# A change to a kernel

A Trainium2 kernel in raw Bass. Each change is traced through the code before it is run; then its result is given, and at the end why.

## The inputs

From the reference program:

~~~python
D_MODEL = 1024
BATCH = 1
SEQ = 256
DEPTH = 1
CHUNK = 64
MIX_WIDTH = D_MODEL
ATT_WIDTH = D_MODEL // 2
HD = 64
N_Q = ATT_WIDTH // HD
N_KV = 2
GROUP = N_Q // N_KV
ML_WIDTH = MIX_WIDTH - ATT_WIDTH
ML_H = 4
ML_D = ML_WIDTH // ML_H
CONV_W = 4
ROPE_THETA = 10000.0
ATT_Q_W = N_Q * HD
ATT_KV_W = N_KV * HD
IN_SIZES = (ATT_Q_W, ATT_KV_W, ATT_KV_W, ML_WIDTH, ML_WIDTH, ML_WIDTH, ML_WIDTH, ML_H, ML_H)
IN_WIDTH = ATT_Q_W + 2 * ATT_KV_W + 4 * ML_WIDTH + 2 * ML_H
N_MEM = 256
MEM_HEADS = 4
MEM_HD = D_MODEL // MEM_HEADS
N_EXPERTS = 32
TOP_K = 4
D_FF = D_MODEL
SWIGLU_LIMIT = 7.0
SWIGLU_ALPHA = 1.702
MOE_BLOCK = 256
DEEPNORM_ALPHA = (2.0 * DEPTH) ** 0.25
DEEPNORM_BETA = (8.0 * DEPTH) ** -0.25
LN_EPS = 1e-5
kernel_name = 'hybrid_swa_mlstm_moe_encoder_layer'
_drawn_inputs = setup_inputs
def setup_inputs(seed: int = 0) -> dict:
    key = jax.random.key(seed)
    ks = iter(jax.random.split(key, 32))
    nrm = lambda shape: jax.random.normal(next(ks), shape, jnp.float32)
    L = DEPTH
    beta = DEEPNORM_BETA
    col_scale = np.concatenate([
        np.ones(ATT_Q_W + ATT_KV_W), np.full(ATT_KV_W, beta),
        np.ones(2 * ML_WIDTH), np.full(ML_WIDTH, beta), np.ones(ML_WIDTH + 2 * ML_H)]).astype(np.float32)
    return {
        'x': nrm((BATCH, SEQ, D_MODEL)),
        'mem': nrm((BATCH, N_MEM, D_MODEL)),
        'w_in': nrm((L, D_MODEL, IN_WIDTH)) * (D_MODEL ** -0.5) * jnp.asarray(col_scale),
        'conv_w': nrm((L, CONV_W, 2 * ML_WIDTH)) * (CONV_W ** -0.5),
        'conv_b': 0.02 * nrm((L, 2 * ML_WIDTH)),
        'attn_sinks': 0.5 * nrm((L, N_Q)),
        'b_igate': 0.1 * nrm((L, ML_H)),
        'b_fgate': jnp.linspace(3.0, 6.0, ML_H)[None, :] + 0.1 * nrm((L, ML_H)),
        'mlstm_norm_w': 1.0 + 0.02 * nrm((L, ML_WIDTH)),
        'w_out': nrm((L, MIX_WIDTH, D_MODEL)) * (MIX_WIDTH ** -0.5) * beta,
        'ln1_g': 1.0 + 0.02 * nrm((L, D_MODEL)),
        'ln1_b': 0.02 * nrm((L, D_MODEL)),
        'w_cq': nrm((L, D_MODEL, D_MODEL)) * (D_MODEL ** -0.5),
        'w_ck': nrm((L, D_MODEL, D_MODEL)) * (D_MODEL ** -0.5),
        'w_cv': nrm((L, D_MODEL, D_MODEL)) * (D_MODEL ** -0.5) * beta,
        'w_co': nrm((L, D_MODEL, D_MODEL)) * (D_MODEL ** -0.5) * beta,
        'ln2_g': 1.0 + 0.02 * nrm((L, D_MODEL)),
        'ln2_b': 0.02 * nrm((L, D_MODEL)),
        'w_router': nrm((L, D_MODEL, N_EXPERTS)) * (D_MODEL ** -0.5),
        'b_router': 0.01 * nrm((L, N_EXPERTS)),
        'w_gu': nrm((L, N_EXPERTS, D_MODEL, 2 * D_FF)) * (D_MODEL ** -0.5) * beta,
        'b_gu': 0.02 * nrm((L, N_EXPERTS, 2 * D_FF)),
        'w_down': nrm((L, N_EXPERTS, D_FF, D_MODEL)) * (D_FF ** -0.5) * beta,
        'b_down': 0.02 * nrm((L, N_EXPERTS, D_MODEL)),
        'ln3_g': 1.0 + 0.02 * nrm((L, D_MODEL)),
        'ln3_b': 0.02 * nrm((L, D_MODEL)),
    }
def setup_inputs(seed=0):
    import zlib
    import numpy as np
    out = dict(_drawn_inputs(seed))
    spreads = {}
    factors = {'conv_b': 8.0,
     'attn_sinks': 56.068,
     'b_igate': 64.0,
     'mlstm_norm_w': 23.522,
     'b_router': 7.414,
     'b_gu': 8.0,
     'b_down': 6.277,
     'ln3_g': 8.03,
     'ln3_b': 7.986}
    for name, (base, spread) in spreads.items():
        noise = np.random.default_rng([zlib.crc32(name.encode()), seed]).standard_normal(out[name].shape)
        drawn = base * np.exp(spread * noise) if base else spread * noise
        out[name] = __import__('jax').numpy.asarray(drawn.astype(out[name].dtype))
    for name, factor in factors.items():
        out[name] = (out[name] * factor).astype(out[name].dtype)
    return out
~~~

## The kernel

This version passes the check below. Parts that the changes do not touch are left out, as marked.

~~~python
from contextlib import ExitStack
import concourse.bass as bass
from concourse import mybir
F32 = mybir.dt.float32
BF16 = mybir.dt.bfloat16
I32 = mybir.dt.int32
U32 = mybir.dt.uint32
ALU = mybir.AluOpType
ACT = mybir.ActivationFunctionType
AX_X = mybir.AxisListType.X
P = 128
D = 1024
SEQ = 256
TT = SEQ // P
KT = D // P
CHUNK = 64
NCHUNK = SEQ // CHUNK
HD = 64
N_Q = 8
N_KV = 2
GROUP = N_Q // N_KV
# ... lines 22 to 27 left out
N_EXP = 32
TOP_K = 4
# ... lines 30 to 35 left out
C_AQ, C_AK, C_MQ, C_MK, C_MV, C_MO, C_GATE = 0, 512, 768, 1280, 1792, 2304, 2816
# ... lines 37 to 40 left out
SLOTS = 32
GROUPS = P // SLOTS
Q = D // GROUPS
# ... lines 44 to 47 left out
SLOT = 4096
# ... lines 49 to 60 stand in the diff
L_STRICT = L_W
ROWS = 3 * 8
L_EVEN = L_STRICT + P
def front_slot(piece):
    n = PIECES.index(piece)
    return n % FRONT_SLOTS, n // FRONT_SLOTS + (n % FRONT_SLOTS > 0)
def layer_program(nc, x, xT, memT, w_kv, w_mq, w_in, conv_p, early, early_par, late, w_out, ln_p, ln2_cols, w_cq, w_ck, w_cv, w_co,
                  w_router, b_router, w_gu, b_gu, w_down, b_down, out):
    with ExitStack() as ctx:
        def sb(name, shape, dt=F32):
            return ctx.enter_context(nc.sbuf_tensor(name, shape, dt))
        def sem(name):
            return ctx.enter_context(nc.semaphore(name))
        ring = sb("ring", [P, RING * SLOT])
        res = sb("res", [P, TT, D])
        late_c = sb("late_c", [P, L_W])
        route_c = sb("route_c", [P, 4 * P])
        brow = sb("brow", [P, N_EXP])
        convp = sb("convp", [P, 8, CONV_W + 1])
# ... lines 80 to 86 stand in the diff
        half = SLOT // 2
        S6, S7, S8, S9, S10, S11 = (slot_words(i) for i in range(6, 12))
        memV = S8[:, 0:half].rearrange("p (t n) -> p t n", t=2)
        ebuf = S8[:, half:SLOT]
        memK = S9[:, 0:half].rearrange("p (k t) -> p k t", k=KT)
        memT_sb = S9[:, half:SLOT].rearrange("p (k t) -> p k t", k=KT)
# ... lines 93 to 95 left out
        tT = xk
        lnp = S11[:, half:SLOT]
# ... lines 98 to 127 left out
        ident = late_c[:, L_ID:L_ID + P]
        scaled_ident = late_c[:, L_AID:L_AID + P]
        first_sel = late_c[:, L_SEL:L_SEL + 1]
        ones, strict = route_c[:, 0:P], route_c[:, P:2 * P]
        router_w = route_c[:, 2 * P:4 * P].rearrange("p (k e) -> p k e", k=KT)
        bdown3 = route_c[:, 0:4 * P].bitcast(BF16)
        iota = late_c[:, L_IOTA:L_IOTA + SLOTS]
        key_row = late_c[:, L_KEYROW:L_KEYROW + N_EXP]
        rank_at = late_c[:, L_RANK:L_RANK + N_EXP]
# ... lines 137 to 142 stand in the diff
        xg_second = sm[:, 0:256].rearrange("p (b g s) -> p b g s", b=2, g=GROUPS)
        xrows = wk[:, 256:256 + Q]
        eq = wk[:, 512:768].rearrange("p (t k s) -> p t k s", t=TT, k=TOP_K)
        hot = wk[:, 768:832].rearrange("p (t s) -> p t s", t=TT)
# ... lines 147 to 154 left out
        bdown_raw, bdown_rest = S9[:, 0:D], S8[:, 0:D]
        bias_w = wk[:, 0:256].rearrange("p (k e) -> p k e", k=KT)
# ... lines 157 to 163 stand in the diff
        scatT = wk[:, 2688:2944]
# ... lines 165 to 175 left out
        first, last = wk[:, 2960:2961], wk[:, 2961:2962]
# ... lines 177 to 180 left out
        logits = wk[:, 3296:3360].rearrange("p (t e) -> p t e", t=TT)
        top8 = wk[:, 3104:3120].rearrange("p (t k) -> p t k", t=TT)
        idx8 = wk[:, 3120:3136].bitcast(U32).rearrange("p (t k) -> p t k", t=TT)
        eg = wk[:, 3144:3152].rearrange("p (t k) -> p t k", t=TT)
        rmax = wk[:, 3152:3154]
        rsum = wk[:, 3154:3156]
# ... lines 187 to 196 stand in the diff
        gln = sm[:, 24:32].rearrange("p (t h) -> p t h", t=TT)
        logf = sm[:, 32:40].rearrange("p (t h) -> p t h", t=TT)
# ... lines 199 to 212 left out
        lag = sm[:, 244:248].rearrange("p (t s) -> p t s", t=TT)
        lrs = sm[:, 248:250]
        cmax = sm[:, 250:258]
        csum = sm[:, 258:266]
        lnt = sm[:, 266:282]
# ... lines 218 to 226 stand in the diff
        conv_landed, bgu_landed = sem("conv_landed"), sem("bgu_landed")
        router_landed, bdown_landed = sem("router_landed"), sem("bdown_landed")
        ln_landed = [sem(f"ln{i}_landed") for i in range(1, 4)]
# ... lines 230 to 241 left out
        var_ready, lnlog_ready, normed = sem("var_ready"), sem("lnlog_ready"), sem("normed")
# ... lines 243 to 245 left out
        rmax_ready, rexp_ready, sel_ready, rank_ready = sem("rmax_ready"), sem("rexp_ready"), sem("sel_ready"), sem("rank_ready")
        tables_ready = sem("tables_ready")
# ... lines 248 to 257 stand in the diff
        hot_ready, hotg_ready, gath_done, xg_ready = sem("hot_ready"), sem("hotg_ready"), sem("gath_done"), sem("xg_ready")
        gcl_ready, sgm_ready, act_ready = sem("gcl_ready"), sem("sgm_ready"), sem("act_ready")
        scT_done, scT_ready, aT_done, aT_ready = sem("scT_done"), sem("scT_ready"), sem("aT_done"), sem("aT_ready")
# ... lines 261 to 266 left out
        weighted, spread_ready, scale_ready, shifted = sem("weighted"), sem("spread_ready"), sem("scale_ready"), sem("shifted")
        def columns(w, c0, n):
            return w[:, c0:c0 + n].rearrange("(k p) n -> p k n", p=P)
        def slot_view(s, n):
            return slot_words(s)[:, 0:KT * n].rearrange("p (k n) -> p k n", k=KT)
# ... lines 272 to 275 left out
                SOURCE[f"{nm}{i}"] = (w, 512 * i, 512)
# ... lines 277 to 286 stand in the diff
        def unit_banks(u):
            p_ = PAIR_COUNT[u][0]
            return psum[2 * p_], psum[2 * p_ + 1]
# ... lines 290 to 297 stand in the diff
                wait_unit(eng, "co_t1" if piece == "co1" else piece)
        def wait_taken(eng, u):
            eng.wait_ge(taken[u], TAKEN_BEFORE[u] + TAKES[u])
        block = ctx.enter_context(nc.Block())
        @block.sync
        def _(sp):
# ... lines 304 to 308 left out
            def load_piece(n, piece):
# ... lines 310 to 313 left out
                sp.dma_start(slot_view(s, width), columns(w, c0, width)).then_inc(slot_landed[s], 16)
            for n, piece in enumerate(PIECES):
# ... lines 316 to 324 left out
                if n == 3:
                    sp.dma_start(memT_sb, memT.rearrange("(k p) t -> p k t", p=P)).then_inc(memT_landed, 16)
            def load_piece_of_expert(e, c):
                src = w_gu[e, c // 2] if c < 4 else w_down[e]
                landed = unit_landed[e * UNITS_PER_EXPERT + c // 2] if c % 2 else slot_landed[chunk_slot(e, c)]
                sp.dma_start(slot_words(chunk_slot(e, c)), src[:, (c % 2) * SLOT:(c % 2) * SLOT + SLOT]).then_inc(landed, 16)
            def load_unit(e, u, i):
                at = UNIT_SLOT[u * UNITS_PER_EXPERT + i] * SLOT
                src = w_gu[bass.ds(e, 1), i].rearrange("o p n -> (o p) n") if i < 2 else w_down[bass.ds(e, 1)].rearrange("o p n -> (o p) n")
                sp.dma_start(ring[:, at:at + 2 * SLOT], src).then_inc(unit_landed[u * UNITS_PER_EXPERT + i], 16)
            for n in range(UNROLL * EXP_CHUNKS):
# ... lines 336 to 339 left out
                if n < RING:
# ... lines 341 to 351 stand in the diff
                        wait_unit(sp, "logit")
                        sp.wait_ge(x2_ready, 1)
                        sp.wait_ge(high_ready, 1)
                load_piece_of_expert(e, c)
            def load_last_pieces(e, i, used):
# ... lines 357 to 360 left out
                sp.dma_start(slot_words(at), src[:, 0:SLOT]).then_inc(slot_landed[at], 16)
# ... lines 362 to 364 left out
                if i < 2:
                    sp.dma_start(slot_words(at + 1), src[:, SLOT:2 * SLOT]).then_inc(done, 16)
                else:
                    sp.dma_start(slot_words(at + 1)[:, 0:half], src[:, SLOT:SLOT + half]).then_inc(half_landed, 16)
# ... lines 369 to 415 left out
        def _(pool):
            steps_done = [0]
            def link(ins):
                steps_done[0] += 1
                ins.then_inc(pool_step, 1)
                pool.wait_ge(pool_step, steps_done[0])
# ... lines 422 to 438 left out
            link(nc.gpsimd.tensor_tensor(bdown_rest, bdown_raw, bdown_parts, ALU.subtract))
            nc.gpsimd.tensor_copy(bdown_parts[N_EXP:2 * N_EXP, :], bdown_rest[N_EXP:2 * N_EXP, :])
# ... lines 441 to 454 stand in the diff
            nc.gpsimd.tensor_copy(bdown3, bdown_parts).then_inc(bdown_moved, 1)
        @block.tensor
        def _(pe):
            mm = nc.tensor.matmul
            def open_unit(u):
                i = UNITS.index(u)
                if i > 1:
                    wait_taken(pe, UNITS[i - 2])
                return unit_banks(u)
            def close_unit(u, ins):
                ins.then_inc(pair_ready[PAIR_COUNT[u][0]], 1)
            def landed(piece):
                s, n = front_slot(piece)
                pe.wait_ge(slot_landed[s], 16 * n)
                return slot_view(s, SOURCE[piece][2])
# ... lines 470 to 489 left out
            def project(u, lhs, order=range(KT), late=None, between=None):
                banks = open_unit(u)
                w = landed(u)
                for t in range(TT):
                    for n, k in enumerate(order):
                        if between and t == 1 and n == 5:
                            between()
                        if late and t == 0 and n == KT // 2:
                            wait_taken(pe, late)
                        ins = mm(banks[t][:], lhs[:, k, t * P:(t + 1) * P], w[:, k, :], start=n == 0, stop=n == KT - 1)
                close_unit(u, ins)
# ... lines 501 to 552 left out
            pe.wait_ge(memT_landed, 16)
# ... lines 554 to 556 left out
            for t in range(TT):
                for h in range(N_Q):
                    g = h // GROUP
                    for par in range(2):
                        c = 2 * t + par
                        o = psum[4 + 2 * t + h // 4][64 * par:64 * par + 64, (h % 4) * P:(h % 4) * P + P]
                        r = 64 * g
# ... lines 564 to 574 stand in the diff
                    ins = nc.tensor.transpose(psum[4 + 2 * t + h // 4][:, (h % 4) * P:(h % 4) * P + P], prob[:, t, h, :], ident)
# ... lines 576 to 591 left out
            close_unit("pv", ins)
# ... lines 593 to 599 stand in the diff
                for k in range(KT):
                    ins = nc.tensor.transpose(b[k // 4][:, (k % 4) * P:(k % 4) * P + P], res[:, t, k * P:(k + 1) * P], ident)
# ... lines 602 to 604 left out
            wait_taken(pe, "x1T0")
            wait_taken(pe, "x1T1")
            project_T("cq0", tT)
            project_T("cq1", tT)
            for h in range(MEM_H):
# ... lines 610 to 612 left out
                for t in range(TT):
                    for k in range(2):
# ... lines 615 to 633 stand in the diff
                    m = 4 * i + q
                    pe.wait_ge(cpT_read, m // 2 + 1)
                    for k in range(2):
                        ins = mm(b[q // 2][:, (q % 2) * 256:(q % 2) * 256 + 256], memV[:, k, m * P:(m + 1) * P], cPT[:, k, m // 2, :],
                                 start=k == 0, stop=k == 1)
# ... lines 639 to 646 stand in the diff
                return ins
            def transpose_half(t, i, bank):
                for k in range(4 * i, 4 * i + 4):
                    ins = nc.tensor.transpose(bank[:, (k % 4) * P:(k % 4) * P + P], res[:, t, k * P:(k + 1) * P], ident)
                return ins
# ... lines 652 to 663 stand in the diff
            def add_rows(t, d):
                mm(psum[2 * t + d][:], scaled_ident, res[:, t, d * 512:(d + 1) * 512], start=False, stop=False, skip_group_check=True)
            banks = open_unit("co_t0")
            out_projection(0, 0, banks[0])
            close_unit("co_t0", out_projection(0, 1, banks[1]))
            banks = open_unit("co_t1")
            out_projection(1, 0, banks[0]).then_inc(co_half, 1)
# ... lines 671 to 721 stand in the diff
                    ins = nc.tensor.transpose(psum[5][:, b * P:(b + 1) * P], xrows.rearrange("p (q b) -> p b q", b=2)[:, b, :], ident)
                ins.then_inc(xgT_done, 1)
            def scatter(end=False):
                for t in range(TT):
                    for d in range(2):
                        r = slice(64 * d, 64 * d + 64)
                        ins = mm(psum[2 * t + d][:], scatT[r, t * P:(t + 1) * P], ysb[r, :], start=False, stop=end,
                                 skip_group_check=True)
# ... lines 730 to 739 stand in the diff
                return cols.rearrange("p (h n) -> p h n", h=2)[:, :, Q * g:Q * g + Q]
# ... lines 741 to 934 left out
        def _(act_e):
            steps_done = [0]
            af = nc.scalar.activation
            def link(ins):
                steps_done[0] += 1
                ins.then_inc(act_step, 1)
                act_e.wait_ge(act_step, steps_done[0])
# ... lines 942 to 996 left out
            wait_taken(act_e, "aq")
            for d, o in SWAP:
                af(qrot[d:d + 32], aqT[o:o + 32], ACT.Copy).then_inc(qrot_ready, 1)
            act_e.wait_ge(bdown_split, 1)
            take_T("ck0", memK[:, 0:4])
            for t in range(TT):
                act_e.wait_ge(sco_ready, t + 1)
                for i in range(2):
                    af(prob[:, t, 4 * i:4 * i + 4, :], psum[4 + 2 * t + i][:].rearrange("p (h k) -> p h k", h=4), ACT.Copy,
                       scale=float(HD) ** -0.5).then_inc(sco_read, 1)
            act_e.wait_ge(hvar_ready, 1)
            link(af(lnt[:, 0:8], hag[:, :, 1], ACT.Ln, bias=epsc))
            af(hrs, lnt[:, 0:8], ACT.Exp, scale=-0.5).then_inc(hln_ready, 1)
            for t in range(TT):
                act_e.wait_ge(pmax_ready, t + 1)
# ... lines 1012 to 1030 stand in the diff
                af(lrs[:, t:t + 1], lnt[:, 8 + t:9 + t], ACT.Exp, scale=-0.5).then_inc(lnlog_ready, 1)
            def take_transposed(u, t, halves):
                wait_unit(act_e, u)
                for i in halves:
# ... lines 1035 to 1041 stand in the diff
            act_e.dma_start(lnp, ln_p[1:2].to_broadcast([P, 2 * D])).then_inc(ln_landed[1], 16)
            take_T("cq0", cqT[:, 0:4])
            take_T("cq1", cqT[:, 4:8])
            for h in range(MEM_H):
                act_e.wait_ge(cmax_ready, h + 1)
                for t in range(TT):
# ... lines 1048 to 1054 stand in the diff
            take_T("oT0", tT[:, 0:4])
# ... lines 1056 to 1073 stand in the diff
            af(xrows, psum[6][:, 0:Q], ACT.Copy).then_inc(xrows_ready, 1)
            act_e.wait_ge(xgT_done, 1)
            af(wk[:, 0:2 * P], psum[5][:, 0:2 * P], ACT.Copy).then_inc(xg_ready, 1)
            act_e.wait_ge(rmax_ready, 1)
            for t in range(TT):
                af(eg[:, t, :], top8[:, t, 0:TOP_K], ACT.Exp, bias=rmax[:, t:t + 1], accum_out=rsum[:, t:t + 1]).then_inc(rexp_ready, 1)
# ... lines 1080 to 1083 left out
            def sigmoid(j):
                act_e.wait_ge(gcl_ready, j + 1)
                af(sgm, gcl, ACT.Sigmoid, scale=SWIGLU_ALPHA).then_inc(sgm_ready, 1)
            def gates(j):
                act_e.wait_ge(scT_done, j + 1)
                af(scatT, psum[7][:, 0:SEQ], ACT.Copy).then_inc(scT_ready, 1)
# ... lines 1090 to 1134 left out
        def _(dve):
            steps_done = [0]
            v = nc.vector
            def link(ins):
                steps_done[0] += 1
                ins.then_inc(dve_step, 1)
                dve.wait_ge(dve_step, steps_done[0])
            def bc(ap, shape):
                return ap.to_broadcast(shape)
            dve.wait_ge(par_landed, 16)
            wait_unit(dve, "akav")
            link(v.tensor_tensor(gi, unit_banks("akav")[1][:, 0:TT * VG].rearrange("p (t g) -> p t g", t=TT)[:, :, P:VG],
                                 bc(bgate.rearrange("p (o g) -> p o g", o=1), [P, TT, 8]), ALU.add))
# ... lines 1148 to 1150 left out
            v.tensor_copy(akT[:, CHUNK:], unit_banks("akav")[0][:, 0:SEQ]).then_inc(taken["akav"], 1)
# ... lines 1152 to 1289 left out
                v.tensor_copy(tT[:, 4 + 2 * i:6 + 2 * i, :], unit_banks("hmT")[i][:].rearrange("p (m t) -> p m t", m=2)).then_inc(taken["hmT"], 1)
# ... lines 1291 to 1331 left out
            v.reduce_sum(router_sums[:, N_EXP:2 * N_EXP], bias_w.rearrange("p k e -> p e k"), AX_X).then_inc(router_scaled, 1)
# ... lines 1333 to 1338 left out
            for h in range(MEM_H):
                dve.wait_ge(cexp_ready, TT * (h + 1))
# ... lines 1341 to 1374 stand in the diff
            for i in range(2):
# ... lines 1376 to 1382 stand in the diff
            half_statistics(1, 0)
            wait_unit(dve, "x2T0")
# ... lines 1385 to 1415 stand in the diff
            v.tensor_copy(npass_i[0:1, 0:1], npass_first[0:1, 0:1]).then_inc(order_ready, 1)
# ... lines 1417 to 1530 left out
            def link(ins):
                tail[0] += 1
                ins.then_inc(tail_step, 1)
                dve.wait_ge(tail_step, tail[0])
# ... lines 1535 to 1598 left out
    aq = w_in[0][:, :C_AK].reshape(D, N_KV, GROUP, HD).transpose(0, 2, 1, 3).reshape(D, C_AK)
# ... lines 1600 to 1620 left out
~~~

## The check

Each version is built for the chip and then run in the instruction-level simulator with its race detector on. The run must end, and the outputs must be finite and agree with the reference within bounds. A version can fail by a data race, a semaphore race, a deadlock, NaN or inf, wrong values, a read of memory that it has not written, or a refusal by the build. The simulator fills memory that was never written with NaN and refuses most reads of bytes that still belong to an earlier tile. The race detector takes semaphore waits and drains, with what follows from them, as order. Queue order serves between TensorE's matmuls and transposes, except in the row-tile case below; on another engine it does not order a compute instruction's write after an earlier compute instruction's read, whatever the distance. It also counts as data races, when nothing orders them, two engines on one PSUM bank and 32-partition quadrant, reads included; two matmuls from different row tiles of one tiling mode into one bank and quadrant; and two Pool instructions in which different Q7 cores both read or both write the same 16 partitions, the cores being counted from each operand's start partition. A wait on an engine's compute instruction covers its earlier compute instructions. Most reads of SBUF or PSUM bytes last written under another tensor's name are refused, padding included.

## Change 1, to the kernel above

~~~diff
--- before.py
+++ after.py
@@ -49,12 +49,12 @@
 RING = 12
 FRONT_SLOTS = 6
 PIECES = ["akav", "mq", "mk", "mo", "mv", "aq", "ck0", "ck1", "cv1", "wo0", "wo1", "cv0", "cq0", "cq1", "co0", "co1"]
-LATE_PIECE, LATE_AT = "co0", 6
+LATE_PIECE, LATE_AT = "co0", 1
 RANK_AT = [0, 1] + [2 + i for i in (21, 11, 10, 12, 16, 3, 23, 5, 18, 8, 19, 26, 13, 27, 6, 7, 9, 4, 25, 15, 1, 24, 22, 0, 20, 14, 2, 17, 29, 28)]
 HEAVY_AT = RANK_AT.index(UNROLL)
 UNITS_PER_EXPERT = EXP_CHUNKS // 2
 UNIT_SLOT = [6, 4, 0, 8, 10, 2]
-FILL_ORDER = [(0, 0), (0, 1), (0, 2), (0, 3), (0, 4), (0, 5), (1, 1), (1, 2), (1, 0), (1, 4), (1, 5), (1, 3)]
+FILL_ORDER = [(0, 2), (0, 0), (0, 1), (0, 4), (0, 5), (0, 3), (1, 1), (1, 2), (1, 0), (1, 4), (1, 5), (1, 3)]
 E_TRI, E_COS, E_SIN, E_NEG, E_POS, E_PAR = 0, 128, 384, 640, 768, 896
 E_W = E_PAR + 8 + 8 + ML_W
 L_ID, L_IOTA, L_KEYROW, L_RANK, L_THR, L_KEY, L_E, L_SEL, L_AID, L_W = 0, 128, 192, 224, 256, 264, 265, 266, 268, 396
@@ -80,7 +80,6 @@
         bgu3 = sb("bgu3", [P, 2 * D_FF], BF16)
         sm = sb("sm", [P, 400])
         wk = sb("wk", [P, 3424])
-        rank_c = sb("rank_c", [P, P + N_EXP])
         psum = [ctx.enter_context(nc.psum_tensor(f"bank{i}", [P, 512], F32)) for i in range(8)]
         def slot_words(i):
             return ring[:, i * SLOT:(i + 1) * SLOT]
@@ -137,6 +136,11 @@
         thresholds = late_c[:, L_THR:L_THR + SEQ // SLOTS]
         key_col = late_c[:, L_KEY:L_KEY + 1]
         e_col = late_c[:, L_E:L_E + 1]
+        cv_t1, cv_t2, cv_t4 = (s.rearrange("p (k n) -> p k n", k=KT // 2) for s in (S6[:, 0:half], S6[:, half:SLOT], S7[:, 0:half]))
+        cv_s1, cv_s2, cv_s3, cv_s4 = (S7[:, half + 512 * i:half + 512 * i + 512].rearrange("p (k t) -> p k t", k=KT // 2) for i in range(4))
+        stage5, stage6, stage7, stage3 = (S7[:, half + 512 * i:half + 512 * i + 512] for i in range(4))
+        stage4 = S7[:, 0:512]
+        values = [[memV[:, t, 512 * i:512 * i + 512] for i in range(2)] for t in range(TT)]
         bgu_raw = S9[:, 0:half]
         bgu_rest = S8[:, 0:half]
         xg = wk[:, 0:256].rearrange("p (b g s) -> p b g s", b=2, g=GROUPS)
@@ -157,7 +161,7 @@
         router_sums, router_rows = wk[:, 256:320], wk[:, 320:384]
         rstd_diag = wk[:, 1664:1664 + P]
         others = wk[:, 448:512].rearrange("p (t e) -> p t e", t=TT)
-        raw = wk[:, 384:448].rearrange("p (t e) -> p t e", t=TT)
+        shift = wk[:, 384:448].rearrange("p (t e) -> p t e", t=TT)
         ysb = wk[:, 2176:2688]
         onehot = wk[:, 2176:2432].rearrange("p (j e) -> p j e", j=8)
         tmp8 = wk[:, 2432:2688].rearrange("p (j e) -> p j e", j=8)
@@ -187,10 +191,7 @@
         cumrow = wk[:, 3168:3200]
         tables_i = wk[:, 2976:3072].bitcast(I32)
         eid_i = wk[:, 3040:3072].bitcast(I32)
-        selm = wk[:, 3232:3264].bitcast(BF16).rearrange("p (t e) -> p t e", t=TT)
-        strict_b, ones_r = (rank_c[:, P // 2 * i:P // 2 * (i + 1)].bitcast(BF16) for i in range(2))
-        strip_sel = rank_c[:, P:P + N_EXP]
-        strip_rows = wk[:, 1664:1664 + P]
+        selm = wk[:, 3232:3296].rearrange("p (t e) -> p t e", t=TT)
         dest = wk[:, 3360:3424].rearrange("p (t e) -> p t e", t=TT)
         gi = sm[:, 0:16].rearrange("p (t g) -> p t g", t=TT)
         gneg = sm[:, 16:24].rearrange("p (t h) -> p t h", t=TT)
@@ -218,9 +219,10 @@
         nwt = sm[:, 282:298]
         epsc = sm[:, 298:299]
         ln2g, ln2b = sm[:, 300:300 + KT], sm[:, 308:308 + KT]
+        lnm = sm[:, 316:318]
         unit_landed = [sem(f"unit_landed{i}") for i in range(UNROLL * UNITS_PER_EXPERT)]
         slot_landed = {i: sem(f"slot_landed{i}") for i in (*range(FRONT_SLOTS), *range(FRONT_SLOTS, RING, 2))}
-        mixer_done = sem("mixer_done")
+        mixer_done, sums_ready, values_ready = sem("mixer_done"), sem("sums_ready"), sem("values_ready")
         x_landed, memT_landed = sem("x_landed"), sem("memT_landed")
         head_landed = [sem(f"head_landed{i}") for i in range(HEAD)]
         early_landed, par_landed, late_landed = sem("early_landed"), sem("par_landed"), sem("late_landed")
@@ -248,10 +250,8 @@
         order_ready = sem("order_ready")
         co_half, low_ready, low_taken = sem("co_half"), sem("low_ready"), sem("low_taken")
         rstd_ready, x2_ready, router_scaled = sem("rstd_ready"), sem("x2_ready"), sem("router_scaled")
-        consts_ready, strips_ready, strips_taken, first_logits = sem("consts_ready"), sem("strips_ready"), sem("strips_taken"), sem("first_logits")
-        hot_first, low_centred = sem("hot_first"), sem("low_centred")
         osel_ready, bias_used = sem("osel_ready"), sem("bias_used")
-        centred, scaled_rows = sem("centred"), sem("scaled_rows")
+        centred, scaled_rows, lnm_ready = sem("centred"), sem("scaled_rows"), sem("lnm_ready")
         high_ready, high_taken = sem("high_ready"), sem("high_taken")
         bdown_split, bdown_moved = sem("bdown_split"), sem("bdown_moved")
         chunk_used = [sem(f"chunk_used{c}") for c in range(EXP_CHUNKS)]
@@ -277,10 +277,10 @@
         def chunk_slot(u, c):
             return UNIT_SLOT[u * UNITS_PER_EXPERT + c // 2] + c % 2
         front_loads = [len(range(s, len(PIECES), FRONT_SLOTS)) - (s == 0) if s < FRONT_SLOTS else 0 for s in range(RING)]
-        UNITS = ["akav", "mq", "mk", "mo", "mv", "aq", "ck0", "ck1", "cv1a", "hmT", "pv", "wo0", "wo1",
-                 "cv0", "x1T0", "x1T1", "cq0", "cq1", "cv1b", "oT0", "oT1", "co_t0", "co_t1", "x2T0", "x2T1", "logit"]
+        UNITS = ["akav", "mq", "mk", "mo", "mv", "aq", "ck0", "ck1", "cvA", "hmT", "pv", "wo0", "wo1",
+                 "cvB0", "cvB1", "cvB2", "x1T0", "x1T1", "cq0", "cq1", "cvC", "oT0", "oT1", "co_t0", "co_t1", "x2T0", "x2T1", "logit"]
         PAIR_COUNT = {u: (i % 2, i // 2 + 1) for i, u in enumerate(UNITS)}
-        TAKES = {u: {"mq": 4, "mk": 4, "cv1a": 1, "cv1b": 3, "x2T1": 1}.get(u, 2) for u in UNITS}
+        TAKES = {u: {"mq": 4, "mk": 4, "cvA": 1, "cvB2": 1, "cvC": 3, "x2T1": 1}.get(u, 2) for u in UNITS}
         pair_taken = [sem("pair_taken0"), sem("pair_taken1")]
         taken = {u: pair_taken[i % 2] for i, u in enumerate(UNITS)}
         TAKEN_BEFORE = {u: sum(TAKES[w] for w in UNITS[i % 2:i:2]) for i, u in enumerate(UNITS)}
@@ -290,8 +290,10 @@
         def wait_unit(eng, u):
             eng.wait_ge(pair_ready[PAIR_COUNT[u][0]], PAIR_COUNT[u][1])
         def wait_piece_used(eng, piece):
-            if piece == "cv1":
-                wait_unit(eng, "cv1b")
+            if piece == "cv0":
+                wait_unit(eng, "cvC")
+            elif piece == "cv1":
+                wait_unit(eng, "cvB2")
             elif piece == "co0":
                 eng.wait_ge(co_half, 1)
             else:
@@ -341,11 +343,11 @@
                     if s < FRONT_SLOTS:
                         wait_piece_used(sp, PIECES[max(i for i in range(len(PIECES)) if i % FRONT_SLOTS == s)])
                     elif s < 8:
-                        sp.wait_ge(mixer_done, 1)
+                        sp.wait_ge(values_ready, 1)
                     elif s == 8:
                         wait_unit(sp, "oT1")
                     elif s == 9:
-                        wait_unit(sp, "cv1b")
+                        wait_unit(sp, "cvC")
                     elif s == 10:
                         sp.wait_ge(cpT_ready, MEM_H)
                     else:
@@ -441,14 +443,38 @@
             link(nc.gpsimd.tensor_copy(bdown_parts[low, :], bdown_rest[low, :]))
             link(nc.gpsimd.tensor_tensor(bdown_raw[low, :], bdown_rest[low, :], bdown_parts[low, :], ALU.subtract))
             link(nc.gpsimd.tensor_copy(bdown_parts[low, :], bdown_raw[low, :]))
-            nc.gpsimd.memset(nwt[:, 13:14], 0.0).then_inc(bdown_split, 1)
+            nc.gpsimd.memset(lnm, 0.0).then_inc(bdown_split, 1)
             nc.gpsimd.memset(scatT, 0.0).then_inc(scT_ready, 1)
+            add, subtract = ALU.add, ALU.subtract
+            tt = nc.gpsimd.tensor_tensor
+            mem_quarter = [[memT_sb[:, 4 * h:4 * h + 4, t * P:t * P + P] for h in range(2)] for t in range(TT)]
+            cv_quarter = [[slot_view(front_slot(f"cv{i}")[0], 512)[:, 4 * h:4 * h + 4, :] for i in range(2)] for h in range(2)]
+            pool.wait_ge(mixer_done, 1)
+            pool.wait_ge(memT_landed, 16)
+            for i in range(2):
+                s, n = front_slot(f"cv{i}")
+                pool.wait_ge(slot_landed[s], 16 * n)
+            link(tt(cv_s1, mem_quarter[1][0], mem_quarter[1][1], add))
+            link(tt(cv_t1, cv_quarter[0][1], cv_quarter[0][0], subtract))
+            link(tt(cv_s2, cv_s1, mem_quarter[0][0], subtract))
+            tt(cv_t2, cv_quarter[1][1], cv_t1, subtract).then_inc(sums_ready, 1)
+            pool.wait_ge(sums_ready, 1)
+            link(tt(cv_s3, mem_quarter[0][0], mem_quarter[1][0], subtract))
+            tt(cv_quarter[0][1], cv_quarter[1][1], cv_quarter[0][1], subtract).then_inc(sums_ready, 1)
+            tt(cv_t4, cv_quarter[1][0], cv_t2, subtract).then_inc(sums_ready, 1)
+            tt(cv_s4, mem_quarter[0][1], cv_s2, subtract).then_inc(sums_ready, 1)
+            wait_taken(pool, "cvA")
+            wait_taken(pool, "cvB0")
+            link(tt(values[0][1], values[0][0], stage6, add))
+            wait_taken(pool, "cvB1")
+            link(tt(values[1][1], values[0][1], stage7, add))
+            link(tt(values[0][1], values[0][1], stage5, add))
+            link(tt(values[1][0], values[1][1], stage4, add))
+            link(tt(values[1][1], values[1][1], stage5, add))
+            wait_taken(pool, "cvB2")
+            tt(values[0][1], values[0][1], stage3, add).then_inc(values_ready, 1)
             low_cols = res[:, 1, 0:512]
             pool.wait_ge(ln_landed[1], 16)
-            pool.wait_ge(var_ready, TT + 2)
-            pool.wait_ge(low_ready, 1)
-            link(nc.gpsimd.tensor_scalar(low_cols, low_cols, lag[:, 1, 0:1], None, ALU.subtract))
-            nc.gpsimd.tensor_tensor(low_cols, low_cols, lnp[:, 0:512], ALU.mult).then_inc(low_centred, 1)
             pool.wait_ge(scaled_rows, 1)
             nc.gpsimd.tensor_tensor(low_cols, low_cols, lnp[:, D:D + 512], ALU.add).then_inc(x2_ready, 1)
             pool.wait_ge(tables_ready, 1)
@@ -564,11 +590,12 @@
                         ins = mm(o, aqT[r:r + 64, h % 4, c * CHUNK:(c + 1) * CHUNK], akT[r:r + 64, c * CHUNK:c * CHUNK + P], start=True, stop=True)
                 ins.then_inc(sco_ready, 1)
             project_T("ck1", memT_sb)
-            def project_rows(t, lhs, w, bank):
-                for k in range(KT):
-                    ins = mm(bank[:], lhs[:, k, t * P:(t + 1) * P], w[:, k, :], start=k == 0, stop=k == KT - 1)
+            def quarter_product(bank, rows, cols):
+                for k in range(KT // 2):
+                    ins = mm(bank[:], rows[:, k, :], cols[:, k, :], start=k == 0, stop=k == KT // 2 - 1)
                 return ins
-            close_unit("cv1a", project_rows(0, memT_sb, landed("cv1"), open_unit("cv1a")[0]))
+            cv0, cv1 = landed("cv0"), landed("cv1")
+            close_unit("cvA", quarter_product(open_unit("cvA")[0], memT_sb[:, 0:4, 0:P], cv0[:, 0:4, :]))
             for t in range(TT):
                 pe.wait_ge(prob_ready, t + 1)
                 for h in range(N_Q):
@@ -593,7 +620,18 @@
             wait_taken(pe, "hmT")
             project("wo0", tT, order=(4, 5, 6, 7, 0, 1, 2, 3), late="pv")
             project("wo1", tT)
-            project("cv0", memT_sb)
+            b = open_unit("cvB0")
+            pe.wait_ge(sums_ready, 1)
+            quarter_product(b[0], cv_s2, cv_t2)
+            close_unit("cvB0", quarter_product(b[1], cv_s1, cv_t1))
+            b = open_unit("cvB1")
+            pe.wait_ge(sums_ready, 2)
+            quarter_product(b[0], cv_s3, cv1[:, 0:4, :])
+            pe.wait_ge(sums_ready, 3)
+            close_unit("cvB1", quarter_product(b[1], memT_sb[:, 4:8, P:2 * P], cv_t4))
+            b = open_unit("cvB2")
+            pe.wait_ge(sums_ready, 4)
+            close_unit("cvB2", quarter_product(b[0], cv_s4, cv1[:, 4:8, :]))
             def transpose_rows(u, t, done):
                 pe.wait_ge(normed, done + t + 1)
                 b = open_unit(u)
@@ -615,19 +653,18 @@
                         ins = mm(psum[4 + h][:, t * N_MEM:(t + 1) * N_MEM], cqT[:, 2 * h + k, t * P:(t + 1) * P], memK[:, 2 * h + k, :],
                                  start=k == 0, stop=k == 1)
                 ins.then_inc(cs_ready, 1)
-            b = open_unit("cv1b")
-            project_rows(1, memT_sb, landed("cv1"), b[0])
+            b = open_unit("cvC")
+            quarter_product(b[0], memT_sb[:, 4:8, 0:P], cv0[:, 4:8, :])
             pe.wait_ge(router_scaled, 1)
-            close_unit("cv1b", mm(b[1][:, 0:2 * N_EXP], ones, router_sums, start=True, stop=True))
+            close_unit("cvC", mm(b[1][:, 0:2 * N_EXP], ones, router_sums, start=True, stop=True))
             for h in range(MEM_H):
                 pe.wait_ge(cprob_ready, h + 1)
                 for t in range(TT):
                     for m in range(2):
                         ins = nc.tensor.transpose(psum[4 + h][:, (2 * m + t) * P:(2 * m + t + 1) * P], cP[:, h, t, m * P:(m + 1) * P], ident)
                 ins.then_inc(cpT_ready, 1)
-            wait_taken(pe, "cv0")
-            wait_taken(pe, "cv1a")
-            wait_taken(pe, "cv1b")
+            pe.wait_ge(values_ready, 1)
+            wait_taken(pe, "cvC")
             for i, u in enumerate(("oT0", "oT1")):
                 b = open_unit(u)
                 for q in range(4):
@@ -639,8 +676,8 @@
                 close_unit(u, ins)
             wait_taken(pe, "oT0")
             w_halves = [landed("co0"), landed("co1")]
-            def out_projection(t, i, bank, tiles=range(KT)):
-                for k in tiles:
+            def out_projection(t, i, bank):
+                for k in range(KT):
                     if (t, i, k) == (0, 0, 4):
                         wait_taken(pe, "oT1")
                     ins = mm(bank[:], tT[:, k, t * P:(t + 1) * P], w_halves[i][:, k, :], start=k == 0, stop=k == KT - 1)
@@ -652,12 +689,6 @@
             def router(t, i, bank):
                 for k in range(4 * i, 4 * i + 4):
                     ins = mm(bank[:, t * N_EXP:(t + 1) * N_EXP], tT[:, k, t * P:(t + 1) * P], router_w[:, k, :], start=k == 0, stop=k == KT - 1)
-                return ins
-            def router_strips(bank):
-                for i in range(KT // GROUPS):
-                    for g in range(GROUPS):
-                        ins = mm(bank[SLOTS * g:SLOTS * g + SLOTS, 0:P], router_w[:, GROUPS * i + g, :], tT[:, GROUPS * i + g, 0:P],
-                                 start=i == 0, stop=i == KT // GROUPS - 1, skip_group_check=True)
                 return ins
             def open_sum(t, d):
                 mm(psum[2 * t + d][:], no_rows[:, 0:P], no_rows, start=True, stop=False, skip_group_check=True)
@@ -671,51 +702,43 @@
             b = open_unit("x2T0")
             transpose_half(0, 0, b[0])
             close_unit("x2T0", transpose_half(0, 1, b[1]))
-            out_projection(1, 1, banks[1], range(0, 2))
-            lg, strips = open_unit("logit")
-            pe.wait_ge(consts_ready, 1)
-            router_strips(strips).then_inc(strips_ready, 1)
-            out_projection(1, 1, banks[1], range(2, 4))
+            close_unit("co_t1", out_projection(1, 1, banks[1]))
             pe.wait_ge(taken["co_t1"], TAKEN_BEFORE["co_t1"] + 1)
             b = unit_banks("x2T1")
             transpose_half(1, 0, b[0]).then_inc(low_ready, 1)
-            pe.wait_ge(strips_taken, 1)
-            mm(strips[:, P:P + N_EXP], strip_rows, strip_sel, start=True, stop=True).then_inc(first_logits, 1)
-            out_projection(1, 1, banks[1], range(4, 7))
-            pe.wait_ge(sel_ready, 1)
-            mm(psum[4][:, 0:32], strict_b, selm[:, 0, :], start=True, stop=True).then_inc(rank_ready, 1)
-            mm(psum[7][:, 0:32], ones_r, selm[:, 0, :], start=True, stop=False, skip_group_check=True)
-            mm(psum[7][:, 32:64], ones_r, selm[:, 0, :], start=False, stop=False, skip_group_check=True)
-            close_unit("co_t1", out_projection(1, 1, banks[1], range(7, KT)))
-            pe.wait_ge(ln_landed[1], 16)
-            mm(psum[5][:], ident, lnp[:, D + 512:2 * D], start=True, stop=False)
+            lg = open_unit("logit")[0]
+            router(0, 0, lg)
+            router(0, 1, lg)
             open_unit("x2T1")
             close_unit("x2T1", transpose_half(1, 1, b[1]))
             pe.wait_ge(low_taken, 1)
             router(1, 0, lg)
             wait_taken(pe, "x2T1")
             close_unit("logit", router(1, 1, lg))
+            mm(psum[5][:], ident, lnp[:, D + 512:2 * D], start=True, stop=False)
+            pe.wait_ge(spread_ready, 1)
+            pe.wait_ge(centred, 2)
+            mm(psum[5][:], rstd_diag, res[:, 1, 512:D], start=False, stop=True).then_inc(high_ready, 1)
+            pe.wait_ge(normed, TT + 1)
+            pe.wait_ge(sel_ready, 1)
+            mm(psum[4][:, 0:32], strict, selm[:, 0, :], start=True, stop=True)
+            mm(psum[4][:, 32:64], ones, selm[:, 0, :], start=True, stop=False)
+            mm(psum[4][:, 32:64], strict, selm[:, 1, :], start=False, stop=True).then_inc(rank_ready, 1)
+            for t in range(TT):
+                ins = mm(psum[7][:, 32:64], ones, selm[:, t, :], start=t == 0, stop=t == 1)
+            ins.then_inc(rank_ready, 1)
+            pe.wait_ge(scT_ready, 1)
+            open_sum(0, 0)
             def strip(bank, g):
                 return psum[bank][SLOTS * g:SLOTS * g + SLOTS, :]
-            def gather_rows(t, strips):
-                for g in strips:
-                    ins = mm(strip(6, g)[:, 0:Q], hot[:, t, :], res[:, t, Q * g:Q * g + Q],
-                             start=t == 0, stop=t == 1, skip_group_check=True)
-                return ins
-            pe.wait_ge(hot_first, 1)
-            pe.wait_ge(normed, TT + 1)
-            gather_rows(0, range(GROUPS))
-            pe.wait_ge(spread_ready, 1)
-            pe.wait_ge(centred, 1)
-            mm(psum[5][:], rstd_diag, res[:, 1, 512:D], start=False, stop=True).then_inc(high_ready, 1)
-            pe.wait_ge(sel_ready, 2)
-            mm(psum[7][:, 0:32], strict_b, selm[:, 1, :], start=False, stop=True, skip_group_check=True)
-            mm(psum[7][:, 32:64], ones_r, selm[:, 1, :], start=False, stop=True, skip_group_check=True).then_inc(rank_ready, 1)
-            pe.wait_ge(scT_ready, 1)
-            open_sum(0, 0)
-            def gather():
+            def gather(first=False):
                 for t in range(TT):
-                    ins = gather_rows(t, range(GROUPS))
+                    if first and t == 1:
+                        pe.wait_ge(x2_ready, 1)
+                        pe.wait_ge(high_taken, 1)
+                    for g in range(GROUPS):
+                        ins = mm(strip(6, g)[:, 0:Q], hot[:, t, :], res[:, t, Q * g:Q * g + Q],
+                                 start=t == 0, stop=t == 1, skip_group_check=True)
                 ins.then_inc(gath_done, 1)
             def transpose_gathered():
                 for b in range(2):
@@ -730,10 +753,7 @@
                         if end:
                             ins.then_inc(scattered, 1)
             pe.wait_ge(hot_ready, 1)
-            pe.wait_ge(high_taken, 1)
-            gather_rows(1, range(GROUPS // 2, GROUPS))
-            pe.wait_ge(x2_ready, 1)
-            gather_rows(1, range(GROUPS // 2)).then_inc(gath_done, 1)
+            gather(first=True)
             wait_taken(pe, "logit")
             sel = osel.to_broadcast([P, SLOTS])
             def half_columns(cols, g):
@@ -1012,19 +1032,16 @@
                 af(prob[:, t], prob[:, t], ACT.Exp).then_inc(pexp_ready, 1)
                 af(asnk[:, t], asnk[:, t], ACT.Exp).then_inc(pexp_ready, 1)
             take_T("ck1", memK[:, 4:8])
-            def take_value_rows(u, t):
+            def take_products(u, stages):
                 wait_unit(act_e, u)
-                af(memV[:, t, 512:D], unit_banks(u)[0][:], ACT.Copy).then_inc(taken[u], 1)
-            take_value_rows("cv1a", 0)
+                for stage, bank in zip(stages, unit_banks(u)):
+                    af(stage, bank[:], ACT.Copy).then_inc(taken[u], 1)
+            take_products("cvA", [values[0][0]])
             for t in range(TT):
                 act_e.wait_ge(pT_ready, t + 1)
                 for i in range(2):
                     af(probT[:, t, 4 * i:4 * i + 4, :], psum[4 + 2 * t + i][:].rearrange("p (h q) -> p h q", h=4), ACT.Copy).then_inc(pT_read, 1)
             take_T("pv", tT[:, 0:4])
-            def take_rows(u, i):
-                wait_unit(act_e, u)
-                for t in range(TT):
-                    af(memV[:, t, 512 * i:512 * i + 512], unit_banks(u)[t][:], ACT.Copy).then_inc(taken[u], 1)
             def rstd(first, t):
                 act_e.wait_ge(var_ready, first + t + 1)
                 link(af(lnt[:, 8 + t:9 + t], lag[:, t, 1:2], ACT.Ln, bias=epsc))
@@ -1035,7 +1052,9 @@
                     af(tT[:, 4 * i:4 * i + 4, t * P:(t + 1) * P], unit_banks(u)[i][:].rearrange("p (k t) -> p k t", k=4), ACT.Copy).then_inc(taken[u], 1)
             rstd(0, 0)
             rstd(0, 1)
-            take_rows("cv0", 0)
+            take_products("cvB0", [stage6, stage5])
+            take_products("cvB1", [stage7, stage4])
+            take_products("cvB2", [stage3])
             take_transposed("x1T0", 0, (1,))
             take_transposed("x1T1", 1, (1,))
             act_e.wait_ge(normed, TT)
@@ -1048,7 +1067,6 @@
                     j = h * TT + t
                     af(cP[:, h, t, :], psum[4 + h][:, t * N_MEM:(t + 1) * N_MEM], ACT.Exp, bias=cmax[:, j:j + 1], scale=float(MEM_HD) ** -0.5,
                        accum_out=csum[:, j:j + 1]).then_inc(cexp_ready, 1)
-            take_value_rows("cv1b", 1)
             for h in range(MEM_H):
                 act_e.wait_ge(cpT_ready, h + 1)
                 af(cPT[:, :, h, :], psum[4 + h][:].rearrange("p (m t) -> p m t", m=2), ACT.Copy).then_inc(cpT_read, 1)
@@ -1056,18 +1074,15 @@
             take_T("oT1", tT[:, 4:8])
             rstd(TT, 0)
             take_transposed("x2T0", 0, (0, 1))
-            act_e.wait_ge(strips_ready, 1)
-            af(strip_rows, unit_banks("logit")[1][:, 0:P], ACT.Copy).then_inc(strips_taken, 1)
             act_e.wait_ge(low_ready, 1)
             af(tT[:, 0:4, P:2 * P], unit_banks("x2T1")[0][:].rearrange("p (k t) -> p k t", k=4), ACT.Copy).then_inc(low_taken, 1)
+            rstd(TT, 1)
             wait_unit(act_e, "x2T1")
             af(tT[:, 4:8, P:2 * P], unit_banks("x2T1")[1][:].rearrange("p (k t) -> p k t", k=4), ACT.Copy).then_inc(taken["x2T1"], 1)
-            rstd(TT, 1)
+            act_e.wait_ge(centred, 1)
             act_e.wait_ge(rstd_ready, 2)
-            act_e.wait_ge(first_logits, 1)
+            af(res[:, 1, 0:512], res[:, 1, 0:512], ACT.Copy, scale=lrs[:, 1:2]).then_inc(scaled_rows, 1)
             af(rstd_diag, ident, ACT.Copy, scale=lrs[:, 1:2]).then_inc(spread_ready, 1)
-            act_e.wait_ge(low_centred, 1)
-            af(res[:, 1, 0:512], res[:, 1, 0:512], ACT.Copy, scale=lrs[:, 1:2]).then_inc(scaled_rows, 1)
             act_e.wait_ge(high_ready, 1)
             af(res[:, 1, 512:D], psum[5][:], ACT.Copy).then_inc(high_taken, 1)
             act_e.wait_ge(gath_done, 1)
@@ -1341,34 +1356,20 @@
                 j = h * TT
                 link(v.reciprocal(csum[:, j:j + 2], csum[:, j:j + 2]))
                 v.tensor_tensor(cP[:, h], cP[:, h], bc(csum[:, j:j + 2].rearrange("p (t o) -> p t o", o=1), [P, TT, N_MEM]), ALU.mult).then_inc(cprob_ready, 1)
-            v.tensor_copy(strict_b, strict)
-            v.memset(ones_r, 1.0)
-            v.reduce_sum(strip_sel, ident.rearrange("p (g e) -> p e g", g=GROUPS), AX_X).then_inc(consts_ready, 1)
-            wait_unit(dve, "cv1b")
-            v.tensor_scalar(router_rows[:, 0:N_EXP], unit_banks("cv1b")[1][:, 0:N_EXP], -1.0, None, ALU.mult).then_inc(taken["cv1b"], 1)
-            v.tensor_tensor(router_rows[:, N_EXP:2 * N_EXP], unit_banks("cv1b")[1][:, N_EXP:2 * N_EXP], brow[:], ALU.add).then_inc(taken["cv1b"], 1)
-            wait_taken(dve, "cv1b")
-            def refine(t):
+            wait_unit(dve, "cvC")
+            dve.wait_ge(values_ready, 1)
+            v.tensor_tensor(values[0][0], values[0][0], unit_banks("cvC")[0][:], ALU.add).then_inc(taken["cvC"], 1)
+            v.tensor_copy(router_rows[:, 0:N_EXP], unit_banks("cvC")[1][:, 0:N_EXP]).then_inc(taken["cvC"], 1)
+            v.tensor_tensor(router_rows[:, N_EXP:2 * N_EXP], unit_banks("cvC")[1][:, N_EXP:2 * N_EXP], brow[:], ALU.add).then_inc(taken["cvC"], 1)
+            wait_taken(dve, "cvC")
+            def fold(t):
                 dve.wait_ge(lnlog_ready, TT + t + 1)
                 newton(lrs[:, t:t + 1], lag[:, t, 1:2], 1, nwt[:, 8 + t:9 + t]).then_inc(rstd_ready, 1)
                 dve.wait_ge(rstd_ready, t + 1)
-            router_out = [unit_banks("logit")[1][:, P:P + N_EXP], unit_banks("logit")[0][:, N_EXP:2 * N_EXP]]
-            def choose(t):
-                link(v.scalar_tensor_tensor(out=raw[:, t, :], in0=router_rows[:, 0:N_EXP], scalar=lag[:, t, 0:1],
-                                            in1=router_out[t], op0=ALU.mult, op1=ALU.add))
-                link(v.scalar_tensor_tensor(out=logits[:, t, :], in0=raw[:, t, :], scalar=lrs[:, t:t + 1], in1=router_rows[:, N_EXP:2 * N_EXP],
+                v.scalar_tensor_tensor(out=lnm[:, t:t + 1], in0=lag[:, t, 0:1], scalar=-1.0, in1=lrs[:, t:t + 1], op0=ALU.mult, op1=ALU.mult).then_inc(lnm_ready, 1)
+                dve.wait_ge(lnm_ready, t + 1)
+                link(v.scalar_tensor_tensor(out=shift[:, t, :], in0=router_rows[:, 0:N_EXP], scalar=lnm[:, t:t + 1], in1=router_rows[:, N_EXP:2 * N_EXP],
                                             op0=ALU.mult, op1=ALU.add))
-                link(v.max(top8[:, t, :], logits[:, t, :]))
-                link(v.memset(top8[:, t, TOP_K:8], 3.0e38))
-                link(v.match_replace(others[:, t, :], top8[:, t, :], logits[:, t, :], -3.0e38))
-                v.tensor_tensor(selm[:, t, :], others[:, t, :], logits[:, t, :], ALU.not_equal).then_inc(sel_ready, 1)
-                return v.max_index(idx8[:, t, :], top8[:, t, :], logits[:, t, :])
-            rank = [psum[4][:, 0:N_EXP], psum[7][:, 0:N_EXP]]
-            def mark_first(t, ready):
-                dve.wait_ge(rank_ready, t + 1)
-                dve.wait_ge(sel_ready, t + 1)
-                link(v.tensor_tensor(hot[:, t, :], bc(rank[t][:, 0:1], [P, SLOTS]), iota, ALU.is_equal))
-                v.tensor_tensor(hot[:, t, :], hot[:, t, :], bc(selm[:, t, 0:1], [P, SLOTS]), ALU.mult).then_inc(ready, 1)
             def half_statistics(t, i):
                 return v.bn_stats(lst[:, t, i, :], res[:, t, 512 * i:512 * i + 512])
             wait_unit(dve, "co_t0")
@@ -1376,7 +1377,7 @@
                 add_to_residual(0, i, unit_banks("co_t0")[i]).then_inc(taken["co_t0"], 1)
             wait_taken(dve, "co_t0")
             statistics(0)
-            refine(0)
+            fold(0)
             dve.wait_ge(co_half, 1)
             add_to_residual(1, 0, unit_banks("co_t1")[0]).then_inc(taken["co_t1"], 1)
             dve.wait_ge(taken["co_t1"], TAKEN_BEFORE["co_t1"] + 1)
@@ -1385,31 +1386,46 @@
             dve.wait_ge(ln_landed[1], 16)
             link(v.scalar_tensor_tensor(out=res[:, 0, :], in0=res[:, 0, :], scalar=lag[:, 0, 0:1], in1=lnp[:, 0:D], op0=ALU.subtract, op1=ALU.mult))
             v.scalar_tensor_tensor(out=res[:, 0, :], in0=res[:, 0, :], scalar=lrs[:, 0:1], in1=lnp[:, D:2 * D], op0=ALU.mult, op1=ALU.add).then_inc(normed, 1)
-            dve.wait_ge(first_logits, 1)
-            choose(0).then_inc(taken["logit"], 1)
-            mark_first(0, hot_first)
             wait_unit(dve, "co_t1")
             add_to_residual(1, 1, unit_banks("co_t1")[1]).then_inc(taken["co_t1"], 1)
             wait_taken(dve, "co_t1")
             link(half_statistics(1, 1))
             v.bn_aggr(lag[:, 1, :], lst[:, 1].rearrange("p c s -> p (c s)")).then_inc(var_ready, 1)
             dve.wait_ge(var_ready, TT + 2)
+            dve.wait_ge(low_ready, 1)
+            v.scalar_tensor_tensor(out=res[:, 1, 0:512], in0=res[:, 1, 0:512], scalar=lag[:, 1, 0:1], in1=lnp[:, 0:512], op0=ALU.subtract,
+                                   op1=ALU.mult).then_inc(centred, 1)
+            fold(1)
             wait_unit(dve, "x2T1")
             v.scalar_tensor_tensor(out=res[:, 1, 512:D], in0=res[:, 1, 512:D], scalar=lag[:, 1, 0:1], in1=lnp[:, 512:D], op0=ALU.subtract,
                                    op1=ALU.mult).then_inc(centred, 1)
-            refine(1)
             wait_unit(dve, "logit")
-            choose(1).then_inc(taken["logit"], 1)
+            for t in range(TT):
+                v.scalar_tensor_tensor(out=logits[:, t, :], in0=unit_banks("logit")[0][:, t * N_EXP:(t + 1) * N_EXP], scalar=lrs[:, t:t + 1], in1=shift[:, t, :],
+                                       op0=ALU.mult, op1=ALU.add).then_inc(taken["logit"], 1)
             wait_taken(dve, "logit")
+            for t in range(TT):
+                ins = v.max(top8[:, t, :], logits[:, t, :])
+            link(ins)
+            link(v.memset(top8[:, :, TOP_K:8], 3.0e38))
+            for t in range(TT):
+                ins = v.match_replace(others[:, t, :], top8[:, t, :], logits[:, t, :], -3.0e38)
+            link(ins)
+            v.tensor_tensor(selm, others, logits, ALU.not_equal).then_inc(sel_ready, 1)
+            for t in range(TT):
+                ins = v.max_index(idx8[:, t, :], top8[:, t, :], logits[:, t, :])
+            link(ins)
             v.tensor_scalar(rmax, top8[:, :, 0], -1.0, None, ALU.mult).then_inc(rmax_ready, 1)
-            mark_first(1, hot_ready)
+            dve.wait_ge(rank_ready, 1)
+            rank = psum[4][:, 0:64].rearrange("p (t e) -> p t e", t=TT)
+            link(v.tensor_tensor(hot, bc(rank[:, :, 0:1], [P, TT, SLOTS]), bc(iota.rearrange("p (o s) -> p o s", o=1), [P, TT, SLOTS]), ALU.is_equal))
+            v.tensor_tensor(hot, hot, bc(selm[:, :, 0:1], [P, TT, SLOTS]), ALU.mult).then_inc(hot_ready, 1)
             v.tensor_tensor(onehot.rearrange("p (t k) e -> p t k e", t=TT),
                             bc(iota[:, 0:N_EXP].rearrange("p (o q e) -> p o q e", o=1, q=1), [P, TT, TOP_K, N_EXP]),
                             bc(idx8[:, :, 0:TOP_K].rearrange("p t (k o) -> p t k o", o=1), [P, TT, TOP_K, N_EXP]), ALU.is_equal)
-            for t in range(TT):
-                ins = v.tensor_copy(dest[:, t, :], rank[t])
-            link(ins)
+            link(v.tensor_copy(dest, rank))
             v.memset(nwt[:, 14:15], 0.0).then_inc(aT_ready, 1)
+            dve.wait_ge(rank_ready, 2)
             count_row = psum[7][:, 32:64]
             link(v.tensor_tensor(steps, bc(count_row[:, 0:1], [P, SEQ // SLOTS]), thresholds, ALU.is_gt))
             link(v.reduce_sum(npass_first, steps, AX_X))
~~~

### Trace

1. The diff, hunk by hunk.
- `LATE_AT` 6 to 1, `FILL_ORDER` reordered: the order of expert loads into ring slots.
- `rank_c` removed: SBUF shrinks.
- Views `cv_t1, cv_t2, cv_t4, cv_s1..4`, `stage3..7` over S6/S7, `values` over `memV`.
- `raw` renamed `shift`; `selm` becomes fp32 at wk 3232:3296; `lnm` at sm 316:318.
- Semaphores `sums_ready`, `values_ready`, `lnm_ready` added; strip semaphores removed.
- `UNITS`, `TAKES`, `wait_piece_used`, and SP waits for slots 6, 7 and 9.
- Pool: new sums and recombination; the low-half centring removed.
- PE: `quarter_product` units cvA, cvB0, cvB1, cvB2, cvC; router, rank and gather reordered.
- ACT: `take_products`; `rstd(TT, 1)` and the scalings moved.
- DVE: values add, `fold`, top-k over both row tiles together.

2. Arithmetic of the seven products. With A[t][h] = `mem_quarter` and B[h][i] = `cv_quarter`: s1 = A10+A11, s2 = s1-A00, s3 = A00-A10, s4 = A01-s2; t1 = B01-B00, t2 = B11-t1, the in-place cv1 quarter = B11-B01, t4 = B10-t2. Products: cvA = A00·B00, stage6 = s2·t2, stage5 = s1·t1, stage7 = s3·(B11-B01), stage4 = A11·t4, stage3 = s4·B11, cvC = A01·B10. Pool forms value01 = P1+stage6, value11 = that + stage7, value01 += stage5, value10 = value11 + stage4, value11 += stage5, value01 += stage3; DVE adds cvC into value00. This is Winograd's scheme with t4 negated, so stage4 is rightly added. The values are correct.

3. Views. `half` = 2048 words. t1 and t2 fill S6, t4 fills S7[0:2048], and each s is 4×128 = 512 words in S7 from 2048 on. The stages are 512 words: stage5 is s1's bytes, stage6 is s2's, stage7 is s3's, stage3 is s4's, and stage4 lies in t4's first 512. All lie in the tensor `ring`. Each reuse needs every reader of the old s or t to be ordered before the ACT write.

4. Units. Indices: cvA 8, hmT 9, pv 10, wo0 11, wo1 12, cvB0 13, cvB1 14, cvB2 15, cvC 20. cvB0 is pair 1, banks 2 and 3, count 7; cvB1 is pair 0, count 8. ACT takes two products for cvB0 and cvB1, one for cvA and cvB2; DVE takes three for cvC. `TAKES` agrees. open_unit(cvB2) waits for cvB0's takes, which precede on ACT. No count is off.

5. Pool's own hazards. s2 reads s1 behind a link; t2 reads t1, and the link on s2 covers t1 as an earlier instruction. `pool.wait_ge(sums_ready, 1)` covers t2 before t4 reads it. The in-place quarter follows the t1 and t2 reads with waits between. All operands start at partition 0, so each Q7 core keeps its own partitions. Closed.

6. Overwrite of s1 by stage5. Its Pool reader is s2, before `sums_ready` 1; its PE reader is `quarter_product(b[1], cv_s1, cv_t1)`, the instruction that closes cvB0. ACT's `wait_unit(act_e, "cvB0")` covers both. Closed by that line.

7. Overwrite of s2 by stage6. The PE reader is in cvB0, covered. Pool has a later reader: `tt(cv_s4, mem_quarter[0][1], cv_s2, subtract).then_inc(sums_ready, 1)`, the fourth increment. Is it ordered before ACT's `af(stage6, ...)`?
- PE before closing cvB0 waits only `pe.wait_ge(sums_ready, 1)`, the t2 instruction. The waits for 2, 3 and 4 come after `close_unit("cvB0", ...)`.
- ACT waits pair_ready[1] >= 7, which is cvB0's close, and writes stage6 as its first product. Before that it runs `rstd(0, 0)` and `rstd(0, 1)`, which wait on `var_ready`, raised by DVE.
- s4 increments nothing but `sums_ready`. The waits on 4 are PE's alone, at cvB2. The next semaphore Pool raises is `pool_step`, which only Pool's link waits on, then `values_ready`, after cvB2.
- `sums_ready` and `values_ready` are new names, so no unchanged left-out line can wait on them.
So no path leads from the s4 read to the ACT write. The bytes ring S7[2560:3072] are read by Pool and written by ACT with nothing between: after `sums_ready` 1 Pool still runs s3, the in-place quarter and t4 before s4, and PE may run cvB0 at once. The Trainium skill's overview says engines run in parallel unless a semaphore stands between them.

8. Other reuses. stage7 over s3: the reader is PE in cvB1, which precedes the close. stage4 over t4: the only reader is cvB1's second product. stage3 over s4: PE's cvB2, closed before the take. S7 reload by SP waits `values_ready`, after all Pool reads of the stages. Only s2 has the extra Pool reader.

9. Loads. cv0 is n=11, slot 5, after aq; cv1 is n=8, slot 2, after mk. cvA needs both and needs no piece later than these. co0 waits cvB2 (slot 2), and cvB2 needs nothing from co0. Slots 0 and 1 fill first, after cq0 and cq1; slots 6 and 7 wait `values_ready`, raised by Pool after cvB2's take. Slot 9 waits cvC, behind which all memT reads lie. The exact use of `LATE_AT` is in left-out lines; the printed waits show no cycle.

10. Values chain. DVE waits `values_ready` before adding into values[0][0], after Pool's read of it. PE waits `values_ready` and `wait_taken(pe, "cvC")` before oT0. Pool's waits on cvA, cvB0, cvB1 and cvB2 takes cover every stage it reads: the wait on cvB0 precedes stage6 and stage5, cvB1 precedes stage7 and stage4. Closed.

11. Router tail. `lnm` = -mean·rstd, so shift = -mean·rstd·colsum + bias, and logits add raw·rstd: right. `selm` ends at 3296, where `logits` begins, so they do not overlap. fp32 `strict` and `ones` are matched with fp32 `selm`. In bank 4 the second `start=True` clears bits, not data (the PSUM page of the Trainium skill), and the first group is complete, so columns 0:32 stay. DVE centres res[1] low after `low_ready`, ACT scales after `centred` 1, Pool adds after `scaled_rows`, and gather waits `x2_ready` and `high_taken`. DVE's high half waits `x2T1`, after its transposes. No fault appears.

12. Weighing. The arithmetic and the operands look legal, space shrinks, and no cycle shows. The one fault, on every schedule for an order-based detector, is step 7: Pool's read of `cv_s2` for `cv_s4` against ACT's write of `stage6` to the same bytes. Timing may often put the read first, since wo0 and wo1 stand between, but between these two engines the detector counts only the order that semaphore waits and drains give. The forecast is a data race in S7.

Verdict before the run: it fails with a data race (chance of passing: 6 in 100).

### Result

The version failed with a data race.

~~~text
RaceCondition: Single-core race (core 0)
WRITE(ring) without proper synchronization with prior op READ(ring) which is Pool instruction #33, but this WRITE is only synchronized with Pool instructions through #29.
Prior Instruction I-525 :  PL TensorTensor out=[dt.float32@ring_set+32256:[[49152, 128], [1, 512]]] in=[dt.float32@ring_set+39936:[[49152, 128], [256, 4], [1, 128]], dt.float32@ring_set+31232:[[49152, 128], [1, 512]]] op=AluOpType.subtract  update:S[sums_ready]++1
Current Instruction I-2784 : ACT Activation wait:S[pair_ready1]>=7 out=[dt.float32@ring_set+31232:[[49152, 128], [1, 512]]] in=[dt.float32@bank2_set:[[512, 128], [1, 512]], 0, 1, 0] func=ActivationFunctionType.Copy  update:S[pair_taken1]++1
~~~

## Trying a fix

Step 7 found it. Pool instruction #33 is the `cv_s4` subtraction, and ring_set+31232 is word 2560 of `S7`, shared by `cv_s2` and `stage6`. ACT's `pair_ready1` >= 7 reaches Pool only through #29, the `cv_t2` instruction. A repair that keeps `stage6` on these bytes must order #33 before that write.

~~~diff
--- before.py
+++ after.py
@@ -1053,4 +1053,5 @@
             rstd(0, 0)
             rstd(0, 1)
+            act_e.wait_ge(sums_ready, 4)
             take_products("cvB0", [stage6, stage5])
             take_products("cvB1", [stage7, stage4])
~~~

The fourth `sums_ready` increment is raised by the `cv_s4` subtraction itself, so ACT writes `stage6` only after that read. Four is the total of the increments, and Pool reaches the fourth before it waits for any product's take, so no cycle appears. The other stages already have their readers ordered. What may remain hidden is an earlier use of the widened `selm` words in a left-out line, or rounding in the seven-product scheme that shifts an expert choice. Chance of passing: 83 in 100.

The patched version passed the check.

The pass confirms that ordering `cv_s4`'s read before the `stage6` write cures the race on simulated schedules; the patched version was not run on a chip. It gives up one overlap: ACT's cvB0 copies, `stage5` included, can no longer run beside Pool's remaining sums. Raising PE's wait before cvB0 closes would be another place, at the cost of holding PE. The seven products all stay.

## Why change 1 failed

The rule is the race detector's: a write needs order, from semaphore waits or drains and what follows from them, after every earlier read of its bytes by another engine. The Trainium skill's overview calls unsynchronized concurrent access a real hazard. Before the change, ACT copied the value products straight into `memV`, so no product landed on an operand that Pool still read. On a chip, an early ACT write would put product data into `cv_s4` and so into `stage3`; how often is not run.

The trace in hindsight. The trace's forecast was right, and step 7 decided it by following `sums_ready` from PE to ACT. The patched version's pass settles, for the simulator, what steps 2, 9 and 11 concluded about the seven-product arithmetic, the slot loads and the router tail; step 9 had left the use of `LATE_AT` to left-out lines. One sentence of step 9 is false: slots 0 and 1 do not fill first. Read through `chunk_slot`, the new `FILL_ORDER` begins with `(0, 2)`, which is slot 4, then names slots 6 and 7, and only then slots 0 and 1. The step's finding of no cycle still held in the run. The two risks that the try's forecast named, the widened `selm` words and rounding, did not show in the check. The report names the read as the prior instruction, so in that simulated run the read came first; the remark in step 12 that timing "may often put the read first" remains a guess as to how often.

To carry over. When a change reuses a scratch region for results, list every reader of the old contents on every engine: the matmul's completion orders its own read, not a later read by the engine that produced the operand.
